# A change to a kernel

A Trainium2 kernel in Tile. Each change is traced through the code before it is run; then its result is given, and at the end why.

## The inputs

From the reference program:

~~~python
D_MODEL = 1024
BATCH = 1
SEQ = 2048
DEPTH = 1
CTX_LEN = 256
GRID_W = 64
EXPAND = 2
D_MIX = EXPAND * D_MODEL
D_S5 = D_MIX // 2
D_LRU = D_MIX - D_S5
S5_GROUP = 16
S5_GROUPS = D_S5 // S5_GROUP
S5_STATE = 64
LRU_HEADS = 16
LRU_HEAD_DIM = D_LRU // LRU_HEADS
LRU_C = 8.0
CONV_W = 4
CONV_PAD = (1, 2)
N_DIR = 2
EPS = 1e-6
kernel_name = "hybrid_s5_rglru_prefix_block"
~~~

The reference program's inputs, by name, type and shape:

~~~text
x: float32 [1, 2048, 1024]
c: float32 [1, 1024]
ctx: float32 [1, 256, 1024]
c_ctx: float32 [1024]
w_mod: float32 [1, 1024, 3072]
b_mod: float32 [1, 3072]
norm_g: float32 [1, 1024]
w_in: float32 [1, 1024, 4096]
s5_a_re: float32 [1, 2, 64, 64]
s5_a_im: float32 [1, 2, 64, 64]
s5_log_step: float32 [1, 2, 64]
s5_b_re: float32 [1, 2, 64, 64, 16]
s5_b_im: float32 [1, 2, 64, 64, 16]
s5_c_re: float32 [1, 2, 64, 16, 64]
s5_c_im: float32 [1, 2, 64, 16, 64]
s5_d: float32 [1, 1024]
s5_w_glu: float32 [1, 1024, 1024]
s5_b_glu: float32 [1, 1024]
lru_conv_w: float32 [1, 4, 1024]
lru_conv_b: float32 [1, 1024]
lru_w_a: float32 [1, 2, 16, 64, 64]
lru_b_a: float32 [1, 2, 1024]
lru_w_x: float32 [1, 2, 16, 64, 64]
lru_b_x: float32 [1, 2, 1024]
lru_lam: float32 [1, 2, 1024]
w_out: float32 [1, 2048, 1024]
final_g: float32 [1024]
~~~

## The kernel

This version passes the check below. Parts that the changes do not touch are left out, as marked.

~~~python
import math
from contextlib import ExitStack
from itertools import chain
import concourse.bass as bass
import concourse.tile as tile
from concourse import mybir
from concourse.masks import make_identity
F32 = mybir.dt.float32
F32R = mybir.dt.float32r
AF = mybir.ActivationFunctionType
ALU = mybir.AluOpType
PSUM = bass.MemoryType.PSUM
DRAM = bass.MemoryType.DRAM
P = 128
D = 1024
KT = 8
L = 2048
LC = 256
ROWS = 32
EPS = 1e-6
G = 64
NCH = 144
T = 16
TWO_PI = 2.0 * math.pi
def merge(main, *sides):
    acc = [0.0] * len(sides)
    for _ in main:
        for i, (gen, rate) in enumerate(sides):
            acc[i] += rate
            while acc[i] >= 1.0:
                acc[i] -= 1.0
                next(gen, None)
RT = {}
def drain(gen):
    if gen is not None:
        for _ in gen:
            pass
class Block:
    def __init__(self, tc, ios):
        self.tc, self.nc = tc, tc.nc
        self.io = ios
    def constants(self, cp):
        nc, io = self.nc, self.io
        self.ident = cp.tile([P, P], F32, name="ident")
        make_identity(nc, self.ident)
        self.eps = cp.tile([P, 1], F32, name="eps")
        nc.vector.memset(self.eps, EPS)
        self.col = {}
    def columns(self, cp, tmp, rows, eng, silu=False):
        nc = self.nc
        n = sum(k for _, k in rows)
        st = tmp.tile([P, P], F32, tag="vst", bufs=2, name="vst")
# ... lines 53 to 58 left out
        ps = self.psT.tile([P, 512], F32, tag="t", name="psv")
        nc.tensor.transpose(ps[:, :n], st[:n, :], self.ident[:n, :n])
        ct = cp.tile([P, n], F32, name=f"vcol{n}")
        nc.vector.tensor_copy(out=ct, in_=ps[:, :n])
        off = 0
        for name, k in rows:
            self.col[name] = ct[:, off:off + k]
            off += k
    def vectors(self, cp, tmp):
        self.columns(cp, tmp, [("norm_g", 8), ("b_mod", 24), ("lru_conv_w", 32), ("lru_conv_b", 8), ("lru_b_a", 16),
                               ("lru_b_x", 16), ("lru_lam", 16), ("s5_b_glu", 8)], self.nc.gpsimd)
    def flat(self, name):
        ap = self.io[name]
        nd = len(ap.shape)
        if nd == 1:
            return ap
        names = " ".join("abcdef"[:nd])
        return ap.rearrange(f"{names} -> ({names})")
    def lam_consts(self, cp, tmp):
        nc, v = self.nc, self.nc.vector
        lam = self.col["lru_lam"]
        t = lambda n: tmp.tile([P, 16], F32, name=n)
# ... lines 81 to 86 left out
        v.reciprocal(out=s, in_=s)
# ... lines 88 to 95 left out
        self.c8h = cp.tile([P, 16], F32, name="c8h")
        self.nc8 = cp.tile([P, 16], F32, name="nc8")
        v.tensor_scalar(out=self.c8h, in0=acc, scalar1=4.0, scalar2=None, op0=ALU.mult)
        v.tensor_scalar(out=self.nc8, in0=acc, scalar1=-8.0, scalar2=None, op0=ALU.mult)
    def adaln(self, cp, tmp):
        nc, v = self.nc, self.nc.vector
        wm = self.io["w_mod"].rearrange("o (k p) n -> p (o k) n", p=P)
        sc = self.cond = cp.tile([P, KT, 2], F32, name="cond")
        v.tensor_copy(out=sc[:, :, 0], in_=self.col["c"])
        v.tensor_copy(out=sc[:, :, 1], in_=self.col["c_ctx"])
        ps2 = self.psG.tile([P, 512], F32, tag="g", name="psm2")
        pm = ps2[:, :32].rearrange("p (j s) -> p j s", s=2)
        prev = None
        for ch in range(9):
            row = None
            if ch < 8:
                w = tmp.tile([P, KT, 256], F32, tag="wmod", bufs=3, name="wmod")
                nc.sync.dma_start(out=w, in_=wm[:, :, ch * 256:(ch + 1) * 256])
                ps = self.psM.tile([P, 512], F32, tag="mm", name="psm")
                for k in range(KT):
                    nc.tensor.matmul(ps[0:2, :256], lhsT=sc[:, k, :], rhs=w[:, k, :], start=(k == 0), stop=(k == KT - 1))
                row = tmp.tile([2, 256], F32, tag="modrow", bufs=2, name="modrow")
# ... lines 118 to 123 left out
        self.ga = cp.tile([P, 2, KT], F32, name="ga")
        self.sh = cp.tile([P, 2, KT], F32, name="sh")
        bm = self.col["b_mod"]
        for s in range(2):
            v.tensor_add(out=self.sh[:, s, :], in0=pm[:, 0:8, s], in1=bm[:, 0:8])
            v.tensor_add(out=self.ga[:, s, :], in0=pm[:, 8:16, s], in1=bm[:, 8:16])
            v.scalar_tensor_tensor(out=self.ga[:, s, :], in0=self.ga[:, s, :], scalar=1.0,
                                   in1=self.col["norm_g"], op0=ALU.add, op1=ALU.mult)
    def gate_row(self, pool, tmp):
        nc, v = self.nc, self.nc.vector
        wm = self.io["w_mod"].rearrange("o (k p) n -> p (o k) n", p=P)
        self.gt = pool.tile([P, D], F32, name="gt")
        nc.sync.dma_start(out=self.gt, in_=self.io["b_mod"][0:1, 2 * D:3 * D].to_broadcast([P, D]))
        cb = tmp.tile([P, KT, P], F32, tag="cb", name="cb")
        v.tensor_copy(out=cb, in_=self.cond[:, :, 0].unsqueeze(2).to_broadcast([P, KT, P]))
        for n in range(4):
            w = tmp.tile([P, KT, 256], F32, tag="wgt", bufs=1, name="wgt")
            nc.sync.dma_start(out=w, in_=wm[:, :, 2 * D + n * 256:2 * D + (n + 1) * 256])
            ps = self.psT.tile([P, 512], F32, tag="t", name="psg")
            for k in range(KT):
                nc.tensor.matmul(ps[:, :256], lhsT=cb[:, k, :], rhs=w[:, k, :],
                                 start=(k == 0), stop=(k == KT - 1))
            sl = slice(n * 256, (n + 1) * 256)
            v.tensor_add(out=self.gt[:, sl], in0=ps[:, :256], in1=self.gt[:, sl])
    def xhat(self, tmp, new, srcs, s, act):
        nc, v = self.nc, self.nc.vector
        n = len(srcs)
        xs = []
        rs = tmp.tile([P, 4], F32, tag="rs", bufs=3, name="rs")
        for i, src in enumerate(srcs):
            x = tmp.tile([P, D], F32, tag="xrow", bufs=6 if not act else 4, name="xrow")
            src(x)
            sq = tmp.tile([P, D], mybir.dt.bfloat16, tag="xf", bufs=2, name="sq")
            nc.scalar.activation(out=sq, in_=x, func=AF.Square, accum_out=rs[:, i:i + 1])
            xs.append(x)
        nc.scalar.activation(out=rs[:, :n], in_=rs[:, :n], func=AF.Sqrt, scale=1.0 / D, bias=self.eps)
        v.reciprocal(out=rs[:, :n], in_=rs[:, :n])
        for i, x in enumerate(xs):
            if act:
                nc.scalar.activation(out=x, in_=x, func=AF.Copy, scale=rs[:, i:i + 1])
            else:
                v.tensor_scalar(out=x, in0=x, scalar1=rs[:, i:i + 1], scalar2=None, op0=ALU.mult)
        yield
        w = n * P
        hi, lo = new()
        for k in range(KT):
            ps = self.psT.tile([P, 512], F32, tag="t", name="pst")
            for i in range(n):
                nc.tensor.transpose(ps[:, i * P:(i + 1) * P], xs[i][:, k * P:(k + 1) * P], self.ident)
            xf = tmp.tile([P, 512], F32, tag="xf", bufs=2, name="xf")
            nc.scalar.activation(out=xf[:, :w], in_=ps[:, :w], func=AF.Identity, bias=self.sh[:, s, k:k + 1],
                                 scale=self.ga[:, s, k:k + 1])
            if act:
                nc.scalar.copy(out=hi[:, k, :w], in_=xf[:, :w])
            else:
                v.tensor_copy(out=hi[:, k, :w], in_=xf[:, :w])
            v.tensor_sub(out=lo[:, k, :w], in0=xf[:, :w], in1=hi[:, k, :w])
            if k % 4 == 3:
                yield
    def xrows(self, q, i):
        def load(t):
            xv = self.io["x"].rearrange("o (r c) d -> c (o r) d", c=64)
            self.nc.sync.dma_start(out=t, in_=xv[16 * q + 4 * i:16 * q + 4 * i + 4])
        return load
    def ctxrows(self, i):
        def load(t):
            self.nc.sync.dma_start(out=t, in_=self.io["ctx"][0, i * P:(i + 1) * P, :])
        return load
    def wblock(self, pool, src, copy):
        nc = self.nc
        lo = pool.tile([P, KT, P], F32R, tag="wlo", bufs=2, name="wlo")
        hi = pool.tile([P, KT, P], F32R, tag="whi", bufs=2, name="whi")
        raw = pool.tile([P, KT, P], F32, tag="wraw", bufs=2, name="wraw")
        nc.sync.dma_start(out=raw, in_=src)
        copy(out=hi, in_=raw)
        nc.vector.tensor_sub(out=lo, in0=raw, in1=hi)
        return hi, lo
    def mm3(self, ps, whi, wlo, xhi, xlo, kt=KT):
        nc = self.nc
        for k in range(kt):
            nc.tensor.matmul(ps, lhsT=whi(k), rhs=xhi(k), start=(k == 0), stop=False)
            nc.tensor.matmul(ps, lhsT=whi(k), rhs=xlo(k), start=False, stop=False)
            nc.tensor.matmul(ps, lhsT=wlo(k), rhs=xhi(k), start=False, stop=(k == kt - 1))
    def projections(self, half, kinds):
# ... lines 208 to 210 left out
        def weights(kind, b):
            cs = base[kind] + b * P
            return self.wblock(self.wp, win[:, :, cs:cs + P], nc.gpsimd.tensor_copy if half else nc.scalar.copy)
        blocks = [(kind, b) for kind in kinds for b in range(8)]
        w = weights(*blocks[0])
        for i, (kind, b) in enumerate(blocks):
# ... lines 217 to 221 left out
            if kind == "u_s5":
                off = 16 if half == 0 else 0
                st = self.stp.tile([P, T, 64 + off], F32, tag="st4", bufs=2, name="zst")
            elif kind == "g_s5":
                st = self.stp.tile([P, T, 64], F32, tag="st4", bufs=2, name="gst")
            for tl in tiles:
                n = 256 if tl == "c" else 512
                xh, xl = self.xh[tl]
                ps = self.psM.tile([P, 512], F32, tag="mm", name="pp")
                self.mm3(ps[:, :n], lambda k: whi[:, k, :], lambda k: wlo[:, k, :],
                         lambda k: xh[:, k, :n], lambda k: xl[:, k, :n])
                if kind in ("u_lru", "g_lru"):
                    o = self.stp.tile([P, 512], F32, tag="st2", bufs=3, name="ust")
# ... lines 235 to 260 left out
    def lru_weights(self, lp, b):
        nc = self.nc
        gw = lp.tile([P, 2, 2, P], F32, tag="gw", bufs=2, name="gw")
        nc.gpsimd.memset(gw[0:64, :, :, 64:128], 0.0)
        nc.gpsimd.memset(gw[64:128, :, :, 0:64], 0.0)
        for w, name in enumerate(("lru_w_a", "lru_w_x")):
            for e in range(2):
                src = self.io[name][0, :, 2 * b + e].rearrange("d i j -> i d j")
                nc.sync.dma_start(out=gw[e * 64:(e + 1) * 64, :, w, e * 64:(e + 1) * 64], in_=src)
        return gw
    def lru(self, lp):
        nc, v = self.nc, self.nc.vector
        X0 = LC + 3
        N = X0 + L
# ... lines 275 to 277 left out
        rows = lambda b: slice(b * P, (b + 1) * P)
        def load(b):
            gw = self.lru_weights(lp, b)
            ut = lp.tile([P, N + 3], F32, tag="ut", bufs=1, name="ut")
            nc.gpsimd.memset(ut[:, 0:1], 0.0)
            nc.gpsimd.memset(ut[:, LC + 1:LC + 4], 0.0)
            nc.gpsimd.memset(ut[:, N + 1:N + 3], 0.0)
            nc.sync.dma_start(out=ut[:, 1:1 + LC], in_=self.U[rows(b), 0:LC])
            nc.sync.dma_start(out=ut[:, X0 + 1:X0 + 1 + L], in_=self.U[rows(b), LC:])
            return gw, ut
        def conv(b, ut):
            xc = lp.tile([P, N], F32, tag="xc", bufs=1, name="xc")
            nc.scalar.activation(out=xc, in_=ut[:, 1:1 + N], func=AF.Identity, bias=cb[:, b:b + 1],
                                 scale=cw[:, 8 + b:9 + b])
            for k in (0, 2, 3):
                v.scalar_tensor_tensor(out=xc, in0=ut[:, k:k + N], scalar=cw[:, k * 8 + b:k * 8 + b + 1],
                                       in1=xc, op0=ALU.mult, op1=ALU.add)
            return xc
        def gates(b, d, gw, xc):
            rr = lp.tile([P, N], F32, tag="rr", bufs=2, name="rr")
            gi = lp.tile([P, N], F32, tag="gi", bufs=3, name="gi")
            bias = [self.col[n][:, d * 8 + b:d * 8 + b + 1] for n in ("lru_b_a", "lru_b_x")]
            for o, n in [(0, X0)] + (tl_x if d == 0 else tl_x[::-1]):
                for w, dst in ((0, rr), (1, gi)):
                    ps = self.psG.tile([P, 512], F32, tag="g", name="pg")
                    nc.tensor.matmul(ps[:, :n], lhsT=gw[:, d, w, :], rhs=xc[:, o:o + n], start=True, stop=True)
                    nc.scalar.activation(out=dst[:, o:o + n], in_=ps[:, :n], func=AF.Sigmoid, bias=bias[w])
                yield rr, gi
        def decay(b, d, rr):
            aa = lp.tile([P, N], F32, tag="aa", bufs=2, name="aa")
            dc = slice(d * 8 + b, d * 8 + b + 1)
            nc.scalar.activation(out=aa, in_=rr, func=AF.Exp, scale=self.nc8[:, dc])
            nc.scalar.activation(out=rr, in_=rr, func=AF.Tanh, scale=self.c8h[:, dc])
            return aa
        def root(rr):
            nc.scalar.activation(out=rr, in_=rr, func=AF.Sqrt)
        def inject(rr, gi, aa):
            v.scalar_tensor_tensor(out=rr, in0=aa, scalar=1.0, in1=rr, op0=ALU.add, op1=ALU.mult)
            v.tensor_mul(out=gi, in0=gi, in1=rr)
        def scan(d, gi, aa):
            f = (lambda t, s: t[:, s]) if d == 0 else (lambda t, s: t[:, s][:, ::-1])
            init = gi[:, LC - 1:LC] if d == 0 else gi[:, 0:1]
            v.tensor_tensor_scan(out=f(gi, c_), data0=f(aa, c_), data1=f(gi, c_), initial=0.0,
                                 op0=ALU.mult, op1=ALU.add)
            v.tensor_tensor_scan(out=f(gi, x_), data0=f(aa, x_), data1=f(gi, x_), initial=init,
                                 op0=ALU.mult, op1=ALU.add)
# ... lines 324 to 326 left out
        for b in range(8):
# ... lines 328 to 352 left out
            yo = lp.tile([P, T, 4, ROWS], F32, tag="rr", bufs=2, name="yo")
            for q in range(4):
                g = lp.tile([P, 512], F32, tag="gl", bufs=2, name="gl")
# ... lines 356 to 361 left out
    def s5_params(self, sp, tmp):
        nc, v = self.nc, self.nc.vector
        S, B3 = [P, G], [P, G, T]
        tt = lambda n: tmp.tile(S, F32, tag="prm_" + n, bufs=1, name="prm_" + n)
        raw = {}
        for nm in ("s5_a_re", "s5_a_im"):
            st = tmp.tile([G, 2, 64], F32, tag="prm_st", bufs=2, name="prm_st")
            nc.sync.dma_start(out=st, in_=self.io[nm][0].rearrange("d g n -> g d n"))
            ps = self.psT.tile([P, 512], F32, tag="t", name="psp")
# ... lines 371 to 380 left out
        mag, th, k, sn, cs, t1 = tt("mag"), tt("th"), tt("k"), tt("sn"), tt("cs"), tt("t1")
# ... lines 382 to 384 left out
        MAGIC = 12582912.0
# ... lines 386 to 399 left out
        self.PR = sp.tile([P, G, T], F32, name="PR")
        self.PI = sp.tile([P, G, T], F32, name="PI")
        QR = tmp.tile([P, T + 1, G], F32, name="QR")
        QI = tmp.tile([P, T + 1, G], F32, name="QI")
# ... lines 404 to 407 left out
        ta = tmp.tile([P, 8, G], F32, name="ta")
# ... lines 409 to 423 left out
        self.A16 = self.cp.tile([P, 2, 2, G], F32, name="A16")
# ... lines 425 to 433 left out
        v.reciprocal(out=den, in_=den)
# ... lines 435 to 444 left out
        self.CE = sp.tile([P, 3] + B3[1:], F32, name="CE")
        self.WE = sp.tile([P, G, 3, T], F32, name="WE")
# ... lines 447 to 450 left out
        for nm, q, sign in (("s5_c_re", 0, 1.0), ("s5_c_im", 1, -1.0)):
            tv = self.CE[:, q].rearrange("p (a b) h -> p a (b h)", b=8)
            for half in range(2):
                st = tmp.tile([P, 4, 2, 64], F32, tag="cst", bufs=1, name="cst")
# ... lines 455 to 457 left out
                ps = self.psG.tile([P, 512], F32, tag="g", name="psc")
# ... lines 459 to 463 left out
        self.BR, self.BI = sp.tile(B3, F32, name="BR"), sp.tile(B3, F32, name="BI")
        def cmul(oR, oI, sR, sI, xR, xI, t):
            sR, sI = (s.unsqueeze(2).to_broadcast(B3) for s in (sR, sI))
            nc.gpsimd.tensor_mul(out=oR, in0=xR, in1=sR)
            nc.gpsimd.tensor_mul(out=t, in0=xI, in1=sI)
            nc.gpsimd.tensor_sub(out=oR, in0=oR, in1=t)
            nc.gpsimd.tensor_mul(out=oI, in0=xI, in1=sR)
            nc.gpsimd.tensor_mul(out=t, in0=xR, in1=sI)
            nc.gpsimd.tensor_add(out=oI, in0=oI, in1=t)
# ... lines 473 to 477 left out
    def s5_tables(self, tp):
        nc, v = self.nc, self.nc.vector
        bb = [tp.tile([P, 2, 2, 2, T], F32, name=f"bblk{i}") for i in range(3)]
        for t in bb:
            v.memset(t, 0.0)
        def product(o, sh, pR, pI, x, xsw):
            t = tp.tile(sh, F32, tag="ot", bufs=1, name="ot")
            v.tensor_mul(out=o, in0=pR, in1=x)
            v.tensor_mul(out=t, in0=pI, in1=xsw)
            v.tensor_add(out=o, in0=o, in1=t)
        def outputs(gq):
            E = tp.tile([P, 2, 4, T, T], F32, tag="E", bufs=2, name="E")
            gs = slice(4 * gq, 4 * gq + 4)
            sh = [P, 4, T, T]
            pR, pI = (p[:, gs, :].unsqueeze(3).to_broadcast(sh) for p in (self.PR, self.PI))
            for c in range(2):
                x, xsw = (self.CE[:, i, gs, :].unsqueeze(2).to_broadcast(sh) for i in (c, c + 1))
                product(E[:, c], sh, pR, pI, x, xsw)
            nc.gpsimd.dma_start(out=self.ED[gq], in_=E.rearrange("p c g i h -> p (c g i h)"))
            return E
        def inputs(gp, W, kt):
            gs = slice(2 * gp, 2 * gp + 2)
            sh = [P, 2, 2 * T, 8]
            pR, pI = (p[:, gs, kt * 8:kt * 8 + 8].unsqueeze(2).to_broadcast(sh) for p in (self.PR, self.PI))
            x, xsw = (self.WE[:, gs, i:i + 2, :].rearrange("p g c h -> p g (c h)").unsqueeze(3).to_broadcast(sh)
                      for i in (1, 0))
            product(W[:, kt].rearrange("p g c h j -> p g (c h) j"), sh, pR, pI, x, xsw)
        def transposed(gp, W):
            Wt = tp.tile([P, 2, 2, 2, P], F32, tag="Wt", bufs=2, name="Wt")
            for g in range(2):
                ps = self.psT.tile([P, 512], F32, tag="t", name="psw")
# ... lines 509 to 517 left out
        def masked(gp):
            gs = slice(2 * gp, 2 * gp + 2)
            blk = bb[gp % 3]
            for c, src in ((0, self.BR), (1, self.BI)):
                for d in range(2):
                    nc.gpsimd.tensor_copy(out=blk[d * 64:(d + 1) * 64, c, :, d, :], in_=src[d * 64:(d + 1) * 64, gs, :])
            return blk
        def lags(E, blk):
            ps = self.psG.tile([P, 512], F32, tag="g", name="psk")
            pk = ps[:, :128].rearrange("p (a g d h) -> p a g d h", a=2, g=2, d=2)
            for a in range(2):
                for g in range(2):
                    for c in range(2):
                        nc.tensor.matmul(pk[:, a, g], lhsT=E[:, c, g, a * 8:a * 8 + 8, :].rearrange("p i h -> p (i h)"),
                                         rhs=blk[:, c, g], start=(c == 0), stop=(c == 1))
            return pk
        def keep(gp, pk, kt_sb):
            q = (gp % 2) * 2
            for a in range(2):
                v.tensor_copy(out=kt_sb[:, a, :, q:q + 2, :], in_=pk[:, a].rearrange("p g d h -> p d g h"))
        def rows(kt_sb):
            ps = self.psG.tile([P, 512], F32, tag="g", name="psk2")
            for a in range(2):
                nc.tensor.transpose(ps[:, a * P:(a + 1) * P], kt_sb[:, a].rearrange("p d g h -> p (d g h)"), self.ident)
            z = ps[0:64, 256:272]
            lag0 = lambda a, d: kt_sb[:, a, d].rearrange("p g h -> p (g h)")
            nc.tensor.matmul(z, lhsT=lag0(0, 0), rhs=self.ident[:, 0:16], start=True, stop=False)
            nc.tensor.matmul(z, lhsT=lag0(1, 1), rhs=self.ident[:, 112:128], start=False, stop=True)
            kk = tp.tile([P, 2 * P], F32, tag="kk", bufs=1, name="kk")
            nc.scalar.copy(out=kk, in_=ps[:, :256])
            return z, kk
        def store(g0, z, kk):
            k0 = tp.tile([64, T], F32, tag="k0", bufs=2, name="k0")
            v.scalar_tensor_tensor(out=k0, in0=self.dmask, scalar=self.d64[:, g0 // 4:g0 // 4 + 1], in1=z,
                                   op0=ALU.mult, op1=ALU.add)
            kd = self.KD[g0:g0 + 4]
            nc.gpsimd.dma_start(out=kd[:, :, 0:15, :].rearrange("g h l k -> (g h) (l k)"), in_=kk[64:128, 0:240])
            nc.gpsimd.dma_start(out=kd[:, :, 16:31, :].rearrange("g h l k -> (g h) (l k)"), in_=kk[0:64, 16:256])
            nc.gpsimd.dma_start(out=kd[:, :, 15, :].rearrange("g h k -> (g h) k"), in_=k0)
        kt_sb = last = quad = None
        made = {}
        for gp in range(G // 2 + 3):
# ... lines 560 to 570 left out
            if gp < G // 2:
# ... lines 572 to 574 left out
                E = E4[:, :, gp % 2 * 2:gp % 2 * 2 + 2]
            yield
            if pg >= 0 and pg < G // 2:
                if pg % 2 == 0:
                    kt_sb = tp.tile([P, 2, 2, 4, T], F32, tag="kts", bufs=2, name="kts")
# ... lines 580 to 582 left out
            if gp < G // 2:
                W = tp.tile([P, 2, 2, 2, T, 8], F32, tag="W", bufs=3, name="W")
# ... lines 585 to 590 left out
    def s5_skip(self, cp, tmp):
        nc, v = self.nc, self.nc.vector
        st = tmp.tile([16, 64], F32, name="dst")
        nc.sync.dma_start(out=st, in_=self.flat("s5_d").rearrange("(a b) -> a b", b=64))
        ps = self.psT.tile([P, 512], F32, tag="t", name="psd")
        nc.tensor.transpose(ps[:64, :16], st, self.ident[:16, :16])
        self.d64 = cp.tile([64, 16], F32, name="d64")
        v.tensor_copy(out=self.d64, in_=ps[:64, :16])
        self.dmask = cp.tile([64, T], F32, name="dmask")
        v.tensor_reduce(out=self.dmask, in_=self.ident[0:64, 0:64].rearrange("p (g h) -> p h g", h=T),
                        axis=mybir.AxisListType.X, op=ALU.add)
    def s5_inputs(self, gp, zt, hb):
        nc = self.nc
        for gl in range(32):
            g = hb * 32 + gl
            gi = gl % 2
            if gi == 0:
                u = self.load_u(gp, g)
                w = gp.tile([P, 2, 2, 2, P], F32, tag="t2", bufs=2, name="wt")
                nc.sync.dma_start(out=w.rearrange("p g k c m -> p g (k c m)"),
                                  in_=self.WD[g:g + 2].rearrange("g p a -> p g a"))
            ps = self.psM.tile([P, 512], F32, tag="mm", name="pw")
            pw = ps[:, :2 * NCH].rearrange("p (c n) -> p c n", c=2)
            for c in range(2):
                for kt in range(2):
                    nc.tensor.matmul(pw[:, c, :], lhsT=w[:, gi, kt, c, :], rhs=u[:, kt, gi, :],
                                     start=(kt == 0), stop=(kt == 1))
            z = zt[:, :, gl, :]
            nc.scalar.copy(out=z[0:64, :, 1:17], in_=pw[0:64, :, 0:16])
            nc.scalar.copy(out=z[64:128, :, 1:17][:, :, ::-1], in_=pw[64:128, :, 0:16])
            src = pw[:, :, 16:].rearrange("p c (q r) -> p c q r", q=4)
            nc.scalar.copy(out=z[0:64, :, 17:145].rearrange("p c (r q) -> p c q r", q=4), in_=src[0:64])
            nc.scalar.copy(out=z[64:128, :, 17:145][:, :, ::-1].rearrange("p c (r q) -> p c q r", q=4),
                           in_=src[64:128])
            yield
    def load_u(self, gp, g):
        nc = self.nc
        u = gp.tile([P, 2, 2, NCH], F32, tag="u", bufs=3, name="u")
        for kt in range(2):
            src = self.ZU[kt, g * 16:(g + 2) * 16].rearrange("(g h) j c -> (h j) g c", g=2)
            nc.sync.dma_start(out=u[:, kt], in_=src)
        return u
    def s5_scan(self, sp, zt, hb):
        nc, v = self.nc, self.nc.vector
        v.memset(zt[:, :, :, 0:1], 0.0)
        gs = slice(hb * 32, hb * 32 + 32)
        for s in range(NCH):
            cur, nxt = zt[:, :, :, s], zt[:, :, :, s + 1]
            p1 = sp.tile([P, 2, 32], F32, tag=f"p1{hb}", bufs=2, name="p1")
            p2 = sp.tile([P, 2, 32], F32, tag=f"p2{hb}", bufs=2, name="p2")
            v.tensor_mul(out=p1, in0=cur, in1=self.A16[:, 0, :, gs])
            v.tensor_mul(out=p2, in0=cur[:, ::-1, :], in1=self.A16[:, 1, :, gs])
            v.tensor_add(out=nxt, in0=nxt, in1=p1)
            v.tensor_add(out=nxt, in0=nxt, in1=p2)
            yield
    def s5_outputs(self, gp, zt, hb):
        nc = self.nc
        for gl in range(32):
            g = hb * 32 + gl
            gi = gl % 2
            if gi == 0:
                u = self.load_u(gp, g)
                e = gp.tile([P, 2, 2, T, T], F32, tag="t2", bufs=2, name="et")
                src = self.ED[g // 4].rearrange("p (c a) -> p c a", c=2)[:, :, g % 4 * 256:g % 4 * 256 + 512]
                nc.sync.dma_start(out=e.rearrange("p c g j h -> p c (g j h)"), in_=src)
                ps = self.psM.tile([P, 512], F32, tag="mm", name="py")
                py = ps.rearrange("p (g a n) -> p g a n", g=2, a=2)
            m = gp.tile([P, 2, T, T], F32, tag="mt", bufs=3, name="mt")
            kd = self.KD[g]
            for kt in range(2):
                src = bass.AP(tensor=kd.tensor, offset=kd.offset + kt * 8 * T, ap=[[31 * T, 16], [T, 8], [1, 2 * P]])
                nc.sync.dma_start(out=m[:, kt].rearrange("p j h -> p (j h)"), in_=src)
            h = gp.tile([P, 2, P], F32, tag="h", bufs=2, name="h")
            z = zt[:, :, gl, 16:144]
            hv = h.rearrange("p c (q r) -> p c q r", q=4)
            nc.scalar.copy(out=hv[0:64], in_=z[0:64].rearrange("p c (r q) -> p c q r", q=4))
            nc.scalar.copy(out=hv[64:128], in_=z[64:128][:, :, ::-1].rearrange("p c (r q) -> p c q r", q=4))
            for a in range(2):
                o = py[:, gi, a, :]
                ms = lambda t: t[:, a * 8:(a + 1) * 8, :].rearrange("p j h -> p (j h)")
                for i in range(2):
                    nc.tensor.matmul(o, lhsT=ms(m[:, i]), rhs=u[:, i, gi, 16:], start=(i == 0), stop=False)
                for i in range(2):
                    nc.tensor.matmul(o, lhsT=ms(e[:, i, gi]), rhs=h[:, i, :], start=False, stop=(i == 1))
            if gi == 1:
                y = gp.tile([P, 4, P], F32, tag="y", bufs=2, name="y")
                nc.scalar.activation(out=y.rearrange("p a n -> p (a n)"), in_=ps, func=AF.Gelu_apprx_tanh)
                dst = self.YT[g - 1:g + 1].rearrange("g (a j) h c -> (j h) (g a) c", a=2)
                nc.scalar.dma_start(out=dst, in_=y)
            yield
    def wfull(self, pool, src, tag, out):
        nc = self.nc
        hi = pool.tile([P, KT, D], F32R, tag=tag + "hi", bufs=1, name=tag + "hi")
        lo = pool.tile([P, KT, D], F32R, tag=tag + "lo", bufs=1, name=tag + "lo")
        out += [hi, lo]
        for k in range(KT):
            raw = pool.tile([P, D], F32, tag="wfraw", bufs=1, name="wfraw")
            nc.sync.dma_start(out=raw, in_=src[k * P:(k + 1) * P, :])
            nc.scalar.copy(out=hi[:, k, :], in_=raw)
            nc.vector.tensor_sub(out=lo[:, k, :], in0=raw, in1=hi[:, k, :])
            yield
    def tok_rows(self, ap, j):
        return ap.rearrange("(r q j) d -> j q r d", q=4, j=T)[j]
    def out_lru(self, op, wl):
        nc, v = self.nc, self.nc.vector
        whi, wlo = wl
        x = self.io["x"].rearrange("o t d -> (o t) d")
        for j in range(T):
            hi, lo = self.split(op, "yl", self.YL.rearrange("(b p) t -> p b t", p=P)[:, :, j * P:(j + 1) * P], P)
            ht = op.tile([P, D], F32, tag="hres", bufs=2, name="hres")
            nc.sync.dma_start(out=ht, in_=self.tok_rows(x, j))
            self.out_tile(op, hi, lo, whi, wlo, ht)
            nc.gpsimd.dma_start(out=self.HP[j], in_=ht)
            yield
    def split(self, op, tag, src, n):
        nc = self.nc
        raw = op.tile([P, KT, n], F32, tag=tag + "r", bufs=1, name=tag + "r")
        hi = op.tile([P, KT, n], F32R, tag=tag + "h", bufs=2, name=tag + "h")
        lo = op.tile([P, KT, n], F32R, tag=tag + "l", bufs=2, name=tag + "l")
        nc.sync.dma_start(out=raw, in_=src)
        nc.scalar.copy(out=hi, in_=raw)
        nc.vector.tensor_sub(out=lo, in0=raw, in1=hi)
        return hi, lo
    def out_tile(self, op, hi, lo, whi, wlo, ht):
        v = self.nc.vector
        for n in range(2):
            cs = slice(n * 512, (n + 1) * 512)
            ps = self.psM.tile([P, 512], F32, tag="mm", name="po")
            self.mm3(ps, lambda k: hi[:, k, :], lambda k: lo[:, k, :],
                     lambda k: whi[:, k, cs], lambda k: wlo[:, k, cs])
            t = op.tile([P, 512], F32, tag="otmp", bufs=2, name="otmp")
            v.tensor_mul(out=t, in0=ps, in1=self.gt[:, cs])
            v.tensor_add(out=ht[:, cs], in0=ht[:, cs], in1=t)
    def glu(self, op, wg):
        nc, v = self.nc, self.nc.vector
        ghi, glo = wg
        bg = self.col["s5_b_glu"]
        ZD = self.ZD.rearrange("(b p) j c -> p b (j c)", p=P)
        N = 256
        def load(jp):
            y = op.tile([P, KT, N], F32, tag="y3", bufs=2, name="y3")
            yh = op.tile([P, KT, N], F32R, tag="yh", bufs=2, name="yh")
            yl = op.tile([P, KT, N], F32R, tag="yl", bufs=2, name="yl")
            for b in range(8):
                for j in range(2):
                    nc.sync.dma_start(out=y[:, b, j * P:(j + 1) * P], in_=self.YT[b * 8:(b + 1) * 8, jp * 2 + j])
            for h in range(2):
                hs = slice(h * 4, h * 4 + 4)
                nc.scalar.copy(out=yh[:, hs], in_=y[:, hs])
                v.tensor_sub(out=yl[:, hs], in0=y[:, hs], in1=yh[:, hs])
            return y, yh, yl
        nxt = load(0)
        for jp in range(8):
            y, yh, yl = nxt
            gs = op.tile([P, 2, KT, 2, 64], F32, tag="gs", bufs=1, name="gs")
            for hf in range(2):
                src = self.GS[hf].rearrange("(b p) j c -> p b j c", p=P)
                nc.sync.dma_start(out=gs[:, hf], in_=src[:, :, jp * 2:jp * 2 + 2, :])
            for b in range(8):
                ps = self.psM.tile([P, 512], F32, tag="mm", name="pgl")
                bs = slice(b * P, (b + 1) * P)
                self.mm3(ps[:, :N], lambda k: ghi[:, k, bs], lambda k: glo[:, k, bs],
                         lambda k: yh[:, k, :], lambda k: yl[:, k, :])
                sg = op.tile([P, N], F32, tag="sg", bufs=2, name="sg")
                nc.scalar.activation(out=sg, in_=ps[:, :N], func=AF.Sigmoid, bias=bg[:, b:b + 1])
                v.tensor_mul(out=y[:, b, :], in0=sg, in1=y[:, b, :])
                sv = y[:, b, :].rearrange("p (j f c) -> p f j c", j=2, f=2)
                v.tensor_mul(out=sv, in0=sv, in1=gs[:, :, b])
                yield
                if b == 3 and jp < 7:
                    nxt = load(jp + 1)
            nc.gpsimd.dma_start(out=ZD[:, :, jp * N:(jp + 1) * N], in_=y)
    def tail(self, op, ws):
        nc, v = self.nc, self.nc.vector
        whi, wlo = ws
        self.fg = op.tile([P, D], F32, name="fg")
        nc.sync.dma_start(out=self.fg, in_=self.flat("final_g").unsqueeze(0).to_broadcast([P, D]))
        out = self.io["out"].rearrange("o t d -> (o t) d")
        ZD = self.ZD.rearrange("(b p) j c -> p b j c", p=P)
        for j in range(T):
            hi, lo = self.split(op, "zl", ZD[:, :, j, :], P)
            ht = op.tile([P, D], F32, tag="ht", bufs=3, name="ht")
            nc.sync.dma_start(out=ht, in_=self.HP[j])
            self.out_tile(op, hi, lo, whi, wlo, ht)
            ot = op.tile([P, D], F32, tag="ot", bufs=2, name="ot")
            ss = op.tile([P, 1], F32, tag="fss", bufs=2, name="fss")
            nc.scalar.activation(out=ot, in_=ht, func=AF.Square, accum_out=ss)
            nc.scalar.activation(out=ss, in_=ss, func=AF.Sqrt, scale=1.0 / D, bias=self.eps)
            v.reciprocal(out=ss, in_=ss)
            v.scalar_tensor_tensor(out=ot, in0=ht, scalar=ss, in1=self.fg, op0=ALU.mult, op1=ALU.mult)
            nc.gpsimd.dma_start(out=self.tok_rows(out, j), in_=ot)
            yield
    def build(self):
        tc, nc = self.tc, self.nc
        with ExitStack() as es:
            pool = lambda st, name, side="left", **k: st.enter_context(
                tc.tile_pool(name=name, bufs=k.pop("bufs", 1), **({} if "space" in k else {"side": side}), **k))
            dp = pool(es, "dram", space=DRAM)
            dt = lambda n, s: dp.tile(s, F32, name=n)
            self.U = dt("U", [D, LC + L])
            self.GL = dt("GL", [D, L])
            self.YL = dt("YL", [D, L])
            self.ZU = dt("ZU", [2, D, 8, NCH])
            self.GS = [dt("GS0", [D, T, 64]), dt("GS1", [D, T, 64])]
            self.YT = dt("YT", [G, T, T, P])
            self.ZD = dt("ZD", [D, T, P])
            self.HP = dt("HP", [T, P, D])
            self.ED = dt("ED", [G // 4, P, 2048])
            self.WD = dt("WD", [G, P, 512])
            self.KD = dt("KD", [G, T, 31, T])
            self.psM = pool(es, "psM", bufs=4, space=PSUM)
            self.psG = pool(es, "psG", bufs=2, space=PSUM)
            self.psT = pool(es, "psT", bufs=2, space=PSUM)
            self.cp = cp = pool(es, "cp")
            with ExitStack() as eP, ExitStack() as eL:
                self.wp = pool(eP, "wp", "right")
                self.stp = pool(eP, "stp", "right")
                self.xh = {}
                def new(pl, q):
                    def make():
                        n = LC if q == "c" else 512
                        self.xh[q] = tuple(pl().tile([P, KT, n], F32R, name=f"x{q}{i}") for i in "hl")
                        return self.xh[q]
                    return make
                xrows = lambda q: [self.xrows(q, i) for i in range(4)]
                with ExitStack() as eA, ExitStack() as eS:
                    xa = pool(eA, "xa")
                    sp = pool(eS, "sp", "right")
                    tu_ = ExitStack()
                    tu = pool(tu_, "tu", "right")
                    with ExitStack() as eX:
                        tx = pool(eX, "tx", "right")
# ... lines 823 to 845 left out
                    def prepare():
                        yield from par
                        tu_.close()
                        with ExitStack() as eT:
                            yield from self.s5_tables(pool(eT, "tp", "right"))
                        eS.close()
                        xb = pool(eP, "xb", "right")
                        with ExitStack() as eT:
                            tx = pool(eT, "tx2", "right")
                            for q in (2, 3):
                                yield from self.xhat(tx, new(lambda: xb, q), xrows(q), 0, True)
                    side = prepare()
                    merge(self.projections(0, ("u_lru", "u_s5", "g_lru", "g_s5")), [side, RT.get("A", 1.0)])
                    drain(side)
                lp = pool(eL, "lp")
                side = chain(range(54), self.lru(lp))
                merge(self.projections(1, ("u_lru", "g_lru", "u_s5", "g_s5")), [side, 4.8])
                eP.close()
                with ExitStack() as e3, ExitStack() as ez1, ExitStack() as ez0:
                    gp = pool(e3, "gp", "right")
                    zp1 = pool(ez1, "zp1", "right")
                    zp0 = pool(ez0, "zp0", "right")
                    zts = [zp.tile([P, 2, 32, NCH + 1], F32, name=f"z{i}") for i, zp in enumerate((zp0, zp1))]
                    merge(self.s5_inputs(gp, zts[0], 0), [side, 1.5])
                    drain(side)
                    eL.close()
                    fp = pool(es, "fp")
                    with ExitStack() as eT:
                        self.tmp = pool(eT, "tmp3")
                        self.gate_row(fp, self.tmp)
                    scans = [self.s5_scan(gp, zts[h], h) for h in range(2)]
                    outs = [self.s5_outputs(gp, zts[h], h) for h in range(2)]
                    with ExitStack() as eO:
                        op = pool(eO, "op")
                        wl, wg, ws = [], [], []
                        load = self.wfull(op, self.io["w_out"][0, D:2 * D, :], "wl", wl)
                        merge(self.s5_inputs(gp, zts[1], 1), [scans[0], 0.9], [load, 0.3])
                        drain(load)
                        side = self.out_lru(op, wl)
                        merge(scans[1], [scans[0], 1.0], [side, 0.075], [outs[0], 0.0])
                        merge(outs[0], [side, 0.1])
                        ez0.close()
                        drain(side)
                    wgp = pool(es, "wgp")
                    merge(outs[1], [self.wfull(wgp, self.io["s5_w_glu"][0], "wg", wg), 0.4])
                    ez1.close()
            with ExitStack() as e4:
                op = pool(e4, "op2")
                wsp = pool(es, "wsp", "right")
                merge(self.glu(op, wg), [self.wfull(wsp, self.io["w_out"][0, 0:D, :], "ws", ws), 0.15])
            with ExitStack() as e5:
                op = pool(e5, "op3")
                drain(self.tail(op, ws))
_INS = ["x", "c", "ctx", "c_ctx", "w_mod", "b_mod", "norm_g", "w_in", "s5_a_re", "s5_a_im", "s5_log_step",
        "s5_b_re", "s5_b_im", "s5_c_re", "s5_c_im", "s5_d", "s5_w_glu", "s5_b_glu", "lru_conv_w", "lru_conv_b",
        "lru_w_a", "lru_b_a", "lru_w_x", "lru_b_x", "lru_lam", "w_out", "final_g"]
_OUTS = [((1, 2048, 1024), "float32")]
def kernel(**inputs):
    import numpy as _np
    import concourse.bacc as _bacc
    import concourse.tile as _tile
    from concourse import mybir as _mybir
    from concourse.bass_utils import run_bass_kernel_spmd as _run
    nc = _bacc.Bacc("TRN2", target_bir_lowering=False, num_devices=1)
    arrays, ios = {}, {}
    for name in _INS:
        a = _np.ascontiguousarray(inputs[name])
        arrays[f"in_{name}_dram"] = a
        ios[name] = nc.dram_tensor(f"in_{name}_dram", a.shape, _mybir.dt.from_np(a.dtype), kind="ExternalInput").ap()
    shape, dtype = _OUTS[0]
    ios["out"] = nc.dram_tensor("out_0_dram", shape, _mybir.dt.from_np(_np.dtype(dtype)), kind="ExternalOutput").ap()
# ... lines 917 to 921 left out
~~~

## The check

Each version is built for the chip and then run in the instruction-level simulator with its race detector on. The run must end, and the outputs must be finite and agree with the reference within bounds. A version can fail by a data race, a semaphore race, a deadlock, NaN or inf, wrong values, a read of memory that it has not written, or a refusal by the build. The simulator fills memory that was never written with NaN and refuses most reads of bytes that still belong to an earlier tile. Tile gives a tile its slot at its first write; tiles of one tag take their slots in the order in which the code first writes them, while other ready work may be reordered; a deadlock over slots is found when the kernel is built.

## Change 1, to the kernel above

~~~diff
--- before.py
+++ after.py
@@ -1,6 +1,6 @@
 import math
 from contextlib import ExitStack
-from itertools import chain
+from itertools import chain, islice
 import concourse.bass as bass
 import concourse.tile as tile
 from concourse import mybir
@@ -143,6 +143,7 @@
             for k in range(KT):
                 nc.tensor.matmul(ps[:, :256], lhsT=cb[:, k, :], rhs=w[:, k, :],
                                  start=(k == 0), stop=(k == KT - 1))
+            yield
             sl = slice(n * 256, (n + 1) * 256)
             v.tensor_add(out=self.gt[:, sl], in0=ps[:, :256], in1=self.gt[:, sl])
     def xhat(self, tmp, new, srcs, s, act):
@@ -678,13 +679,13 @@
                 dst = self.YT[g - 1:g + 1].rearrange("g (a j) h c -> (j h) (g a) c", a=2)
                 nc.scalar.dma_start(out=dst, in_=y)
             yield
-    def wfull(self, pool, src, tag, out):
+    def wfull(self, pool, rp, src, tag, out):
         nc = self.nc
         hi = pool.tile([P, KT, D], F32R, tag=tag + "hi", bufs=1, name=tag + "hi")
         lo = pool.tile([P, KT, D], F32R, tag=tag + "lo", bufs=1, name=tag + "lo")
         out += [hi, lo]
         for k in range(KT):
-            raw = pool.tile([P, D], F32, tag="wfraw", bufs=1, name="wfraw")
+            raw = rp.tile([P, D], F32, tag="wfraw", bufs=1, name="wfraw")
             nc.sync.dma_start(out=raw, in_=src[k * P:(k + 1) * P, :])
             nc.scalar.copy(out=hi[:, k, :], in_=raw)
             nc.vector.tensor_sub(out=lo[:, k, :], in0=raw, in1=hi[:, k, :])
@@ -696,13 +697,13 @@
         whi, wlo = wl
         x = self.io["x"].rearrange("o t d -> (o t) d")
         for j in range(T):
-            hi, lo = self.split(op, "yl", self.YL.rearrange("(b p) t -> p b t", p=P)[:, :, j * P:(j + 1) * P], P)
+            hi, lo = self.split_rows(op, "yl", self.YL.rearrange("(b p) t -> p b t", p=P)[:, :, j * P:(j + 1) * P], P)
             ht = op.tile([P, D], F32, tag="hres", bufs=2, name="hres")
             nc.sync.dma_start(out=ht, in_=self.tok_rows(x, j))
             self.out_tile(op, hi, lo, whi, wlo, ht)
             nc.gpsimd.dma_start(out=self.HP[j], in_=ht)
             yield
-    def split(self, op, tag, src, n):
+    def split_rows(self, op, tag, src, n):
         nc = self.nc
         raw = op.tile([P, KT, n], F32, tag=tag + "r", bufs=1, name=tag + "r")
         hi = op.tile([P, KT, n], F32R, tag=tag + "h", bufs=2, name=tag + "h")
@@ -728,18 +729,12 @@
         ZD = self.ZD.rearrange("(b p) j c -> p b (j c)", p=P)
         N = 256
         def load(jp):
-            y = op.tile([P, KT, N], F32, tag="y3", bufs=2, name="y3")
-            yh = op.tile([P, KT, N], F32R, tag="yh", bufs=2, name="yh")
-            yl = op.tile([P, KT, N], F32R, tag="yl", bufs=2, name="yl")
+            y = op.tile([P, KT, N], F32, tag="y3", bufs=3, name="y3")
             for b in range(8):
                 for j in range(2):
                     nc.sync.dma_start(out=y[:, b, j * P:(j + 1) * P], in_=self.YT[b * 8:(b + 1) * 8, jp * 2 + j])
-            for h in range(2):
-                hs = slice(h * 4, h * 4 + 4)
-                nc.scalar.copy(out=yh[:, hs], in_=y[:, hs])
-                v.tensor_sub(out=yl[:, hs], in0=y[:, hs], in1=yh[:, hs])
-            return y, yh, yl
-        nxt = load(0)
+            return y
+        nxt = self.split(op, load(0))
         for jp in range(8):
             y, yh, yl = nxt
             gs = op.tile([P, 2, KT, 2, 64], F32, tag="gs", bufs=1, name="gs")
@@ -751,35 +746,65 @@
                 bs = slice(b * P, (b + 1) * P)
                 self.mm3(ps[:, :N], lambda k: ghi[:, k, bs], lambda k: glo[:, k, bs],
                          lambda k: yh[:, k, :], lambda k: yl[:, k, :])
+                if b == 0 and jp < 7:
+                    yn = load(jp + 1)
                 sg = op.tile([P, N], F32, tag="sg", bufs=2, name="sg")
                 nc.scalar.activation(out=sg, in_=ps[:, :N], func=AF.Sigmoid, bias=bg[:, b:b + 1])
                 v.tensor_mul(out=y[:, b, :], in0=sg, in1=y[:, b, :])
                 sv = y[:, b, :].rearrange("p (j f c) -> p f j c", j=2, f=2)
                 v.tensor_mul(out=sv, in0=sv, in1=gs[:, :, b])
+                if b % 2 == 1:
+                    nc.gpsimd.dma_start(out=ZD[:, b - 1:b + 1, jp * N:(jp + 1) * N], in_=y[:, b - 1:b + 1, :])
+                if b == 4 and jp < 7:
+                    nxt = self.split(op, yn)
                 yield
-                if b == 3 and jp < 7:
-                    nxt = load(jp + 1)
-            nc.gpsimd.dma_start(out=ZD[:, :, jp * N:(jp + 1) * N], in_=y)
-    def tail(self, op, ws):
+    def split(self, op, y):
+        yh = op.tile([P, KT, 256], F32R, tag="yh", bufs=2, name="yh")
+        yl = op.tile([P, KT, 256], F32R, tag="yl", bufs=2, name="yl")
+        for h in range(2):
+            hs = slice(h * 4, h * 4 + 4)
+            self.nc.scalar.copy(out=yh[:, hs], in_=y[:, hs])
+            self.nc.vector.tensor_sub(out=yl[:, hs], in0=y[:, hs], in1=yh[:, hs])
+        return y, yh, yl
+    def tail(self, op, hp, ws):
         nc, v = self.nc, self.nc.vector
         whi, wlo = ws
-        self.fg = op.tile([P, D], F32, name="fg")
-        nc.sync.dma_start(out=self.fg, in_=self.flat("final_g").unsqueeze(0).to_broadcast([P, D]))
+        fg = hp.tile([P, D], F32, name="fg")
+        nc.sync.dma_start(out=fg, in_=self.flat("final_g").unsqueeze(0).to_broadcast([P, D]))
         out = self.io["out"].rearrange("o t d -> (o t) d")
-        ZD = self.ZD.rearrange("(b p) j c -> p b j c", p=P)
-        for j in range(T):
-            hi, lo = self.split(op, "zl", ZD[:, :, j, :], P)
-            ht = op.tile([P, D], F32, tag="ht", bufs=3, name="ht")
+        ZD = self.ZD.rearrange("(b p) j c -> p b (j c)", p=P)
+        def load(jp):
+            y = op.tile([P, KT, 256], F32, tag="y3", bufs=3, name="y3")
+            nc.sync.dma_start(out=y, in_=ZD[:, :, jp * 256:(jp + 1) * 256])
+            return y
+        def rows(j):
+            ht = hp.tile([P, D], F32, tag="ht", bufs=4, name="ht")
             nc.sync.dma_start(out=ht, in_=self.HP[j])
-            self.out_tile(op, hi, lo, whi, wlo, ht)
-            ot = op.tile([P, D], F32, tag="ot", bufs=2, name="ot")
-            ss = op.tile([P, 1], F32, tag="fss", bufs=2, name="fss")
-            nc.scalar.activation(out=ot, in_=ht, func=AF.Square, accum_out=ss)
-            nc.scalar.activation(out=ss, in_=ss, func=AF.Sqrt, scale=1.0 / D, bias=self.eps)
-            v.reciprocal(out=ss, in_=ss)
-            v.scalar_tensor_tensor(out=ot, in0=ht, scalar=ss, in1=self.fg, op0=ALU.mult, op1=ALU.mult)
-            nc.gpsimd.dma_start(out=self.tok_rows(out, j), in_=ot)
-            yield
+            return ht
+        nxt = self.split(op, load(0))
+        yn = load(1)
+        hts = [rows(0), rows(1)]
+        for jp in range(8):
+            _, yh, yl = nxt
+            for i in range(2):
+                j = jp * 2 + i
+                ht = hts.pop(0)
+                cs = slice(i * P, (i + 1) * P)
+                self.out_tile(hp, yh[:, :, cs], yl[:, :, cs], whi, wlo, ht)
+                if i == 0 and jp < 7:
+                    nxt = self.split(op, yn)
+                if i == 1 and jp < 6:
+                    yn = load(jp + 2)
+                if j + 2 < T:
+                    hts.append(rows(j + 2))
+                ot = hp.tile([P, D], F32, tag="ot", bufs=2, name="ot")
+                ss = hp.tile([P, 1], F32, tag="fss", bufs=2, name="fss")
+                nc.scalar.activation(out=ot, in_=ht, func=AF.Square, accum_out=ss)
+                nc.scalar.activation(out=ss, in_=ss, func=AF.Sqrt, scale=1.0 / D, bias=self.eps)
+                v.reciprocal(out=ss, in_=ss)
+                v.scalar_tensor_tensor(out=ot, in0=ht, scalar=ss, in1=fg, op0=ALU.mult, op1=ALU.mult)
+                nc.gpsimd.dma_start(out=self.tok_rows(out, j), in_=ot)
+                yield
     def build(self):
         tc, nc = self.tc, self.nc
         with ExitStack() as es:
@@ -802,6 +827,7 @@
             self.psG = pool(es, "psG", bufs=2, space=PSUM)
             self.psT = pool(es, "psT", bufs=2, space=PSUM)
             self.cp = cp = pool(es, "cp")
+            eW = ExitStack()
             with ExitStack() as eP, ExitStack() as eL:
                 self.wp = pool(eP, "wp", "right")
                 self.stp = pool(eP, "stp", "right")
@@ -866,36 +892,41 @@
                     zp1 = pool(ez1, "zp1", "right")
                     zp0 = pool(ez0, "zp0", "right")
                     zts = [zp.tile([P, 2, 32, NCH + 1], F32, name=f"z{i}") for i, zp in enumerate((zp0, zp1))]
-                    merge(self.s5_inputs(gp, zts[0], 0), [side, 1.5])
+                    merge(self.s5_inputs(gp, zts[0], 0), [side, RT.get("L2", 1.5)])
                     drain(side)
                     eL.close()
                     fp = pool(es, "fp")
-                    with ExitStack() as eT:
-                        self.tmp = pool(eT, "tmp3")
-                        self.gate_row(fp, self.tmp)
                     scans = [self.s5_scan(gp, zts[h], h) for h in range(2)]
                     outs = [self.s5_outputs(gp, zts[h], h) for h in range(2)]
+                    wg = []
                     with ExitStack() as eO:
+                        wlp = pool(eO, "wlp")
+                        wl = []
+                        load = self.wfull(wlp, wlp, self.io["w_out"][0, D:2 * D, :], "wl", wl)
+                        with ExitStack() as eT:
+                            gate = self.gate_row(fp, pool(eT, "tmp3"))
+                            merge(self.s5_inputs(gp, zts[1], 1), [scans[0], RT.get("S0", 2.0)], [load, 0.3],
+                                  [gate, RT.get("G", 0.3)])
+                            drain(gate)
+                        drain(load)
                         op = pool(eO, "op")
-                        wl, wg, ws = [], [], []
-                        load = self.wfull(op, self.io["w_out"][0, D:2 * D, :], "wl", wl)
-                        merge(self.s5_inputs(gp, zts[1], 1), [scans[0], 0.9], [load, 0.3])
-                        drain(load)
                         side = self.out_lru(op, wl)
-                        merge(scans[1], [scans[0], 1.0], [side, 0.075], [outs[0], 0.0])
-                        merge(outs[0], [side, 0.1])
+                        merge(scans[0], [side, RT.get("O1", 0.05)])
+                        merge(scans[1], [outs[0], RT.get("Z0", 0.2)], [side, RT.get("O2", 0.02)])
+                        drain(outs[0])
                         ez0.close()
+                        merge(islice(outs[1], 18), [side, RT.get("O3", 0.5)])
                         drain(side)
-                    wgp = pool(es, "wgp")
-                    merge(outs[1], [self.wfull(wgp, self.io["s5_w_glu"][0], "wg", wg), 0.4])
+                    wgp = pool(eW, "wgp")
+                    merge(outs[1], [self.wfull(wgp, pool(ez1, "wgr"), self.io["s5_w_glu"][0], "wg", wg), 0.55])
                     ez1.close()
-            with ExitStack() as e4:
-                op = pool(e4, "op2")
-                wsp = pool(es, "wsp", "right")
-                merge(self.glu(op, wg), [self.wfull(wsp, self.io["w_out"][0, 0:D, :], "ws", ws), 0.15])
-            with ExitStack() as e5:
-                op = pool(e5, "op3")
-                drain(self.tail(op, ws))
+            with eW, ExitStack() as e4:
+                ws = []
+                op = pool(e4, "op2", "right")
+                wsp = pool(e4, "wsp", "right")
+                merge(self.glu(op, wg), [self.wfull(wsp, wsp, self.io["w_out"][0, 0:D, :], "ws", ws), 0.15])
+                eW.close()
+                drain(self.tail(op, pool(es, "hp"), ws))
 _INS = ["x", "c", "ctx", "c_ctx", "w_mod", "b_mod", "norm_g", "w_in", "s5_a_re", "s5_a_im", "s5_log_step",
         "s5_b_re", "s5_b_im", "s5_c_re", "s5_c_im", "s5_d", "s5_w_glu", "s5_b_glu", "lru_conv_w", "lru_conv_b",
         "lru_w_a", "lru_b_a", "lru_w_x", "lru_b_x", "lru_lam", "w_out", "final_g"]
~~~

### Trace

1. Hunks in order.
- Import: `islice` added.
- `gate_row`: a `yield` after the eight matmuls into `psT` tag "t", so it becomes a generator.
- `wfull`: new pool argument `rp` for tag "wfraw"; hi and lo stay in `pool`.
- `out_lru` calls `split_rows`, the old `split` renamed.
- `glu`: `load` returns only `y` ("y3", bufs 3); a new `split` makes "yh" and "yl"; stores to ZD move to pairs of b.
- `tail`: works in pairs of j, with "y3", "yh", "yl" in `op`, and "ht", "ot", "fss", "otmp", `fg` in `hp`.
- `build`: new stack `eW`; gate interleaved with `s5_inputs`; pools "wlp", "op", "wgp", "wgr"; new rates; `islice(outs[1], 18)`; "op2", "wsp" on the right; "hp" opened after `eW.close()`.

2. Is the gate row finished before `out_tile` reads `self.gt`? `merge(self.s5_inputs(gp, zts[1], 1), ..., [gate, RT.get("G", 0.3)])` has 32 trips, and 32 × 0.3 gives 9 calls. The generator needs 5 calls: four yields and the last addition. `drain(gate)` follows anyway, before tmp3 closes and before `side` takes its first step. At each yield one "t" bank holds the sums, and the next call reads it before the next `psg` is made. Two banks suffice. The removed `self.tmp` has no other reader in the printed lines.

3. The first weight load, `wl`: 32 × 0.3 gives 9 calls against the 8 of k = 0..7, and `drain(load)` stands below. `out += [hi, lo]` runs on the first call, and `whi, wlo = wl` in `out_lru` runs later. All eight k slices are written.

4. The scans. `scans[0]` takes 64 steps beside `s5_inputs`, which leaves 80 for `merge(scans[0], [side, ...])`. So zts[0] is complete before `outs[0]` starts. But does `scans[0]` at 2.0 overtake the inputs? It works on zts[0], whose inputs finished in the earlier merge, so the rate does not matter. `scans[1]` starts after `s5_inputs(..., 1)` has ended. `outs[0]` gets about 28 calls and `drain(outs[0])` does the rest before `ez0.close()`. `outs[1]` starts only after `scans[1]` is exhausted. The order holds.

5. PSUM in the mixed phase: `outs` holds one `psM` bank across a yield from gl even to gl odd, and `out_lru` takes two "mm" tiles, each consumed inside its own call. Four buffers are enough. The bank that `outs` holds is freed by its own Gelu at the next odd gl, and that does not depend on `out_lru`.

6. Pool nesting. Left: cp, fp, wlp, tmp3 (closed), op; `eO` closes op and then wlp; next wgp, then wgr on top. Right: gp, zp1, zp0 (closed). `ez1.close()` leaves wgr first, then zp1, both tops of their sides. `eW` is left after wgr, with only wgp above fp. Then hp opens in its place. No stack order is violated.

7. Space in the last phase, in bytes per partition. op2: y3 24576, yh 16384, yl 16384, gs 8192, sg 2048, together 67584. wsp: 65536 + 4096 = 69632. wgp 65536, fp 4096. The sum is 206848. The printed cp tiles (ident 512, A16 1024, a 128-column tile 512, several of 64) add roughly 2.5 KiB. The Trainium skill gives about 208 KiB usable, 212992 bytes. The printed part fits, though cp's left-out parts prevent an exact total. The wl phase holds the same tiles as before, divided differently between pools.

8. Is `wg` fully loaded before `glu`? The line is `merge(outs[1], [self.wfull(wgp, pool(ez1, "wgr"), self.io["s5_w_glu"][0], "wg", wg), 0.55])`. `s5_outputs` yields 32 times. `merge(islice(outs[1], 18), [side, ...])` takes exactly 18: islice stops after the 18th item without drawing a nineteenth. Therefore 14 yields remain, gl = 18..31.

9. Run `acc[i] += rate` by hand for those 14 trips. Trip 1: 0.55. Trip 2: 1.10, call 1, left 0.10. Trip 4: 1.20, call 2. Trip 6: 1.30, call 3. Trip 8: 1.40, call 4. Trip 10: 1.50, call 5, left 0.50. Trip 11: 1.05, call 6, left 0.05. Trip 13: 1.15, call 7, left 0.15. Trip 14: 0.70, no call. The total is seven, as 14 × 0.55 = 7.7 says, with no rounding near an integer.

10. What do seven calls write? Each `next` on `wfull` runs one body of `for k in range(KT)` up to its yield. Call 1 does k = 0, call 4 does k = 3, call 7 does k = 6. k = 7 needs an eighth call. Is there a drain? `merge` ends with its main loop and does not drain the sides. The generator is an anonymous argument, so nothing can resume it; the next line is `ez1.close()`. The old line gave 32 × 0.4 = 12.8, twelve calls, enough for all eight.

11. Who else writes `hi[:, 7, :]` and `lo[:, 7, :]` of "wghi" and "wglo"? None of the printed lines: only `nc.scalar.copy(out=hi[:, k, :], in_=raw)` and the subtraction below it. In `glu`, `ghi, glo = wg` succeeds, as the list was filled on call 1. For jp = 0, b = 0, `mm3` runs k = 0..7, and at k = 7 the operand `ghi[:, 7, 0:128]` lies in bytes that this tile never received. The left side there held wlp and op before, so the bytes are an earlier tile's or unwritten.

12. The remaining places. `ws`: 64 yields × 0.15 gives 9 calls, enough for eight. `glu` splits `yn` at b = 4, after its load at b = 0; the two yh slots are the current and the next, and the older pair's matmuls are all issued. y3 holds at most two live tiles plus a draining store. ZD slices `b - 1:b + 1` cover b = 0..7 in four stores, each after the product of its second b. In `tail` "ht" has three live at most, of four slots.

13. Weighing: the missing k = 7 slice is certain on every schedule, since the count is fixed when the code is traced. Space in step 7 is tight but the printed total fits. The forecast is that the first gated-unit matmuls read weight bytes never written by their tile, and the simulator refuses that read or meets NaN there.

Verdict before the run: it reads memory that it has not written, or goes out of bounds (chance of passing: 3 in 100).

### Result

The version read memory that it had not written, or went out of bounds.

~~~text
RuntimeError: Attempt to read data for sbuf tensor wghi_12390 (id: 1733) accessed memory that's potentially conflicting with
  - wlhi_8286 (line 684, 
~~~

## Trying a fix

Step 10 found this fault. The tile read, `wghi_12390`, is the "wg" tile whose k = 7 slice is missing; `wlhi_8286`, made at line 684, is the earlier owner of those bytes. The message is cut there. The repair must supply the eighth call before `ez1.close()`.

~~~diff
--- before.py
+++ after.py
@@ -919,5 +919,7 @@
                         drain(side)
                     wgp = pool(eW, "wgp")
-                    merge(outs[1], [self.wfull(wgp, pool(ez1, "wgr"), self.io["s5_w_glu"][0], "wg", wg), 0.55])
+                    load = self.wfull(wgp, pool(ez1, "wgr"), self.io["s5_w_glu"][0], "wg", wg)
+                    merge(outs[1], [load, 0.55])
+                    drain(load)
                     ez1.close()
             with eW, ExitStack() as e4:
~~~

`drain(load)` runs k = 7 while "wgr" is still open, so both weight tiles are whole before `glu`, whatever the rate. No tile or pool is added, and the pools keep their order. The `ws` load already gets nine calls. What remains is a fault hidden behind the first: the last phase's sum of 206848 bytes is tight, but the build got past it, and `tail` has not yet been shown to run. Chance of passing: 90 in 100.

The patched version passed the check.

The pass confirms that the missing k = 7 call was the fault, and `drain(load)` cures it with `wgp` and `wgr` still in use. No hunk was tested alone, and the version was not run on a chip. The last slice is now traced after the last trip of `outs[1]`, so its interleaving in the code is given up. The `ws` load beside `glu` also has no drain; nine calls cover its eight, so a drain there would only harden it.

## Why change 1 failed

`merge` ends with its main generator and leaves its sides where they stand, so a load is complete only if the remaining trips times the rate reach its steps, or a drain or a later `merge` runs the rest before its tiles are read. The rule comes from the code of `merge`. Before the change, the 32 trips at 0.4 protected these lines. On a chip (not run) the matmuls would use leftover bytes as weights for k = 7, so the gate would be wrong there too.

The trace in hindsight. Steps 8 to 11 decided it, and they hold. The message settles step 11's either-or: the bytes were an earlier tile's. Step 7 says "The wl phase holds the same tiles as before", which is false but without effect on the verdict: `cb` and `wgt` of tmp3 (12288 bytes) now stand beside `wlp` while the weights load. `op`, opened after tmp3 closes, is larger, so that phase's peak is unchanged. Step 12's count of "y3" holds in `tail` too, since `load(jp + 2)` comes after the split of pair jp + 1. Step 7's total leaves cp's unprinted tiles out, as it says; the patched version passed, so they fit.

To carry over. When a main generator is shortened, for instance by `islice`, multiply its remaining yields by each side's rate and compare with the steps the side needs, unless a drain or a later `merge` runs the rest in time.
